# A change to a kernel

A Trainium2 kernel in Tile. Each change is traced through the code before it is run; then its result is given, and at the end why.

## The inputs

From the reference program:

~~~python
D_MODEL = 1024
BATCH = 1
SEQ = 512
DEPTH = 2
N_MIXERS = 4
EPS = 1e-6
Q_BLOCK = 128
D_FF = 4 * D_MODEL
DSA_HEADS = 8
DSA_HEAD_DIM = D_MODEL // DSA_HEADS
IDX_HEADS = 8
IDX_DIM = 64
TOPK_MAX = 256
DSA_IN = 3 * D_MODEL + IDX_HEADS * IDX_DIM + IDX_DIM + IDX_HEADS
CONV_WIDTH = 31
MLA_HEADS = 16
MLA_Q_LORA = 384
MLA_KV_LORA = 256
MLA_NOPE = 64
MLA_ROPE = 32
MLA_V = 64
ROPE_THETA = 10000.0
MLA_IN = MLA_Q_LORA + MLA_KV_LORA + MLA_ROPE
GDN_HEADS = 8
GDN_DK = 128
GDN_DV = 128
GDN_CONV = 4
GDN_CHUNK = 64
GDN_HK = GDN_HEADS * GDN_DK
GDN_HV = GDN_HEADS * GDN_DV
GDN_IN = 2 * GDN_HK + 2 * GDN_HV + 2 * GDN_HEADS
_first_inputs = first_inputs
_narrow_inputs = first_inputs
N_EVEN = (DEPTH + 1) // 2
N_ODD = DEPTH // 2
NORM_EPS = 1e-6
RG_WIDTH = D_MODEL
RG_HEADS = 8
RG_HEAD_DIM = RG_WIDTH // RG_HEADS
RG_CONV = 4
RG_C = 8.0
RG_CONV_LEFT = 2
SC_WIDTH = D_MODEL
SC_CONV = 3
SC_CONV_LEFT = 1
EVEN_IN = 2 * RG_WIDTH + 4 * SC_WIDTH
EVEN_MIX = RG_WIDTH + SC_WIDTH
def setup_inputs(seed=0):
    out = dict(first_inputs(seed))
    for name, value in second_inputs(seed + 1).items():
        if name != "x":
            out[name + "_2"] = value
    return out
def setup_inputs(seed=0):
    import zlib
    import numpy as np
    out = dict(_drawn_inputs(seed))
    spreads = {}
    factors = {'even_norm_post_2': 2.693,
     'rg_conv_b_2': 8.0,
     'rg_gate_b_2': 8.0,
     'odd_norm_post_2': 3.616,
     'gla_norm_g_2': 3.165}
    for name, (base, spread) in spreads.items():
        noise = np.random.default_rng([zlib.crc32(name.encode()), seed]).standard_normal(out[name].shape)
        drawn = base * np.exp(spread * noise) if base else spread * noise
        out[name] = __import__('jax').numpy.asarray(drawn.astype(out[name].dtype))
    for name, factor in factors.items():
        out[name] = (out[name] * factor).astype(out[name].dtype)
    return out
~~~

## The kernel

This version passes the check below. Parts that the changes do not touch are left out, as marked.

~~~python
from contextlib import ExitStack
import concourse.bass as bass
import concourse.tile as tile
from concourse import mybir
from concourse._compat import with_exitstack
F32 = mybir.dt.float32
F32R = mybir.dt.float32r
U32 = mybir.dt.uint32
AF = mybir.ActivationFunctionType
ALU = mybir.AluOpType
PSUM = bass.MemoryType.PSUM
P = 128
NT = 512
KD = 8
EPS = 1e-6
NEG = -1e30
GONE = -3e38
TOPK = 128
TAPS = 31
NF = 64
WIN = 126
STEP = WIN - 30
NDFT = 3 * P + 2 * STEP
XZ = [("x", 0), ("x", 1), ("x", 2)]
# ... lines 25 to 28 left out
VEC = {}
_n = 0
for _name, _w in (
    ("gmix", 16), ("gmlp", 16), ("gfin", 8), ("bpw1", 16), ("bdw", 8),
    ("lng", 8), ("lnb", 8), ("bpw2", 8), ("epre", 8), ("epost", 8), ("rcw", 32), ("rcb", 8),
    ("rgb", 32), ("rlam", 16), ("scw", 24), ("opre", 8), ("opost", 8), ("bgl", 8), ("glg", 2),
    ("ikg", 1), ("ikb", 1), ("wtap", 8 * TAPS),
):
    VEC[_name] = _n
    _n += _w
NVEC = _n
NEED = 16
@with_exitstack
def tile_model(ctx, tc, xT, wall, gwall, vecs, opost, wglr, wdw, dft, out):
    nc = tc.nc
    act, dve, pool, pe = nc.scalar, nc.vector, nc.gpsimd, nc.tensor
    NCH = wall.shape[0]
    ctx.enter_context(tc.manual_schedule())
    const = ctx.enter_context(tc.tile_pool(name="const", bufs=1))
    stage = ctx.enter_context(tc.tile_pool(name="stage", bufs=1))
    ring = ctx.enter_context(tc.tile_pool(name="ring", bufs=1))
    big = ctx.enter_context(tc.tile_pool(name="big", bufs=1))
    ps = ctx.enter_context(tc.tile_pool(name="ps", bufs=1, space=PSUM))
    R = 3
    AHEAD = 4
    RGH, XAB, DCH, HDH, TKH, FIN = 0.7, 6, 2, 1.3, 1.5, 0.8
    PQ = 2
    XCUTS, WCUTS = [(0, 1), (1, 2), (2, 4), (4, 6), (6, 8)], {1: 256, 2: 512, 4: 768, 6: 1024}
    HEAT, NHEAT = 128, 10
    YF = (1, 2)
    YU, YA, YB = (1, 1), (2, 3), (3, 3)
    CUTS = [(dve, 3, 8), (act, 0, 2), (dve, 2, 3)]
    DIRECT, TG = 2, 0.6
    HS = 1
    AT, AV, ATH, ATW = 3, 5, 2, 3
    def psum(tag, name):
        n = {"mm": 3, "a": 2, "b": 2, "c": 1}[tag]
        return ps.tile([P, NT], F32, tag=tag, name=name, bufs=n)
    st = {"split": 0, "dma": 0, "lo": [dve], "own": None, "credit": 0.0, "rot": 0}
    staged, ready = {}, {}
    def dma_to(p):
        while st["dma"] <= min(p, NCH - 1):
            j = st["dma"]
            t = stage.tile([P, 1024], F32, tag="stg", name="stg", bufs=AHEAD)
            nc.sync.dma_start(t, wall[j])
            staged[j] = t
            st["dma"] += 1
    def slot(pool_, n):
        return [pool_.tile([P, 1024], F32R, tag=t, name=t, bufs=n) for t in ("whi", "wlo")]
    def split_to(i):
        while st["split"] <= min(i, NCH - 1):
            c = st["split"]
            dma_to(c + AHEAD - 1)
            src = staged.pop(c)
            own = st["own"](c) if st["own"] else None
            hi, lo = own or slot(ring, R)
            eng = st["lo"][c % len(st["lo"])]
            act.activation(hi, src, AF.Copy)
            eng.tensor_tensor(out=lo, in0=src, in1=hi, op=ALU.subtract)
            ready[c] = (hi, lo)
            st["split"] += 1
    cur = [0]
    def weights(ahead=None):
        i = cur[0]
        cur[0] += 1
        split_to(i + (R - 1 if ahead is None else ahead))
        return ready.pop(i)
    bg = []
    WAIT = 1
    def step(n=1.0):
        if n == "all":
            for g in list(bg):
                try:
                    next(g)
                except StopIteration:
                    bg.remove(g)
            return
        st["credit"] += n
        while st["credit"] >= 1.0 and bg:
            for g in list(bg):
                try:
                    if next(g) == WAIT:
                        continue
                    st["credit"] -= 1.0
                    bg.remove(g)
                    bg.insert(st["rot"], g)
                except StopIteration:
                    bg.remove(g)
                break
            else:
                break
        if not bg:
            st["credit"] = 0.0
    def drain():
        while bg:
            step()
    def mac(o, hi, lo, k, w, xh, xl, first, last, ns=slice(0, NT)):
        pe.matmul(o, lhsT=hi[:, w], rhs=xh[:, k, ns], start=first, stop=False)
        pe.matmul(o, lhsT=hi[:, w], rhs=xl[:, k, ns], start=False, stop=False)
        pe.matmul(o, lhsT=lo[:, w], rhs=xh[:, k, ns], start=False, stop=last)
    def chunk(o, xh, xl, hook=0, wt=None, ks=range(KD), ns=slice(0, NT)):
        hi, lo = wt or weights()
        for k in ks:
            mac(o, hi, lo, k, slice(k * P, (k + 1) * P), xh, xl, k == 0, k == KD - 1, ns)
            if k % 2 and hook:
                step(hook)
    HALVES = [slice(0, 64), slice(64, P)]
    HT = [slice(0, NT // 2), slice(NT // 2, NT)]
    def kouter2(xh, xl, lag, feed, after, tick=lambda: None, finish=None):
# ... lines 138 to 140 left out
        def part(half, k, n):
            hi, lo = wp[k]
            w = slice((n % 2) * 256, (n % 2) * 256 + 256)
            mac(outs[half][n // 2][:, w], hi, lo, k, slice(n * P, (n + 1) * P), xh, xl, k == 0 and n % 2 == 0, k == KD - 1 and n % 2 == 1, HT[half])
        for s in range(KD + lag):
            if s < KD:
                wp[s] = weights(0)
            for half, k in ((0, s), (1, s - lag)):
                if not 0 <= k < KD:
                    continue
                feed(half, k)
# ... lines 152 to 165 left out
    vec = const.tile([P, NVEC], F32, name="vec")
    nc.sync.dma_start(vec[:, :NEED], vecs[:, :NEED])
    def V(name, i=0, n=1):
        o = VEC[name] + i
        return vec[:, o:o + n]
    warm = const.tile([P, 1], F32, name="warm")
    dve.memset(warm, 0.0)
    act.activation(warm, warm, AF.Copy)
    h = big.tile([P, KD, NT], F32, name="h")
    XH = big.tile([P, KD, NT], F32R, name="XH")
    XL = big.tile([P, KD, NT], F32R, name="XL")
    w01 = [stage.tile([P, 1024], F32, tag="stg", name="stg", bufs=AHEAD) for c in range(2)]
    at = 0
# ... lines 179 to 185 left out
    rs = const.tile([P, NT], F32, name="rs")
# ... lines 187 to 191 left out
    ident = const.tile([P, P], F32, name="ident")
    dve.memset(ident, 1.0)
    pool.affine_select(ident, ident, pattern=[[-1, P]], compare_op=ALU.is_equal, fill=0.0, base=0, channel_multiplier=1)
    onesc = const.tile([P, 1], F32, name="onesc")
    dve.memset(onesc, 1.0 / 1024)
    eps = const.tile([P, 1], F32, name="eps")
# ... lines 198 to 200 left out
    rs2 = const.tile([P, NT], F32, name="rs2")
    sacc = const.tile([P, NT], F32, name="sacc")
    sacc2 = const.tile([P, NT], F32, name="sacc2")
    tmp_pool = [None]
    def tmp(name="t"):
        return tmp_pool[0].tile([P, NT], F32, tag="t", name=name, bufs=tmp_pool[1])
    def operand(k, g, ts=slice(0, NT), eng=dve):
        act.activation(XH[:, k, ts], h[:, k, ts], AF.Copy, scale=g)
        if eng is pool:
            t = tmp("hg")
            pool.tensor_scalar(t[:, ts], h[:, k, ts], g, None, op0=ALU.mult)
            pool.tensor_tensor(out=XL[:, k, ts], in0=t[:, ts], in1=XH[:, k, ts], op=ALU.subtract)
        else:
            dve.scalar_tensor_tensor(XL[:, k, ts], h[:, k, ts], g, XH[:, k, ts].bitcast(F32), op0=ALU.mult, op1=ALU.subtract)
    def add_sq(k, src, acc, scale=1.0, eng=pool):
        if k == 0:
            act.activation(acc, src, AF.Square, scale=scale)
        else:
            t = tmp("sq")[:, :src.shape[-1]]
            act.activation(t, src, AF.Square, scale=scale)
            eng.tensor_tensor(out=acc, in0=acc, in1=t, op=ALU.add)
    def prime(func):
        act.activation(warm, warm, func)
    def means(m, acc, col, scale_col, js=range(4)):
        for j in js:
            pe.matmul(m[:, col + j:col + j + 1], lhsT=acc[:, j * P:(j + 1) * P], rhs=scale_col, start=True, stop=True)
    def spread(dst, cols, js=range(4), tag="c"):
        b = psum(tag, "spread")
        for j in js:
            pe.transpose(b[:, j * P:(j + 1) * P], cols[:, j:j + 1].to_broadcast([P, P]), ident)
        s = slice(js[0] * P, (js[-1] + 1) * P)
        act.activation(dst[:, s], b[:, s], AF.Copy)
    def small(name):
        return const.tile([P, 4], F32, tag="small", name=name, bufs=6)
    def rsqrt_cols(dst, src):
        s = small("sd")
        n = src.shape[-1]
        act.activation(s[:, :n], src, AF.Sqrt, bias=eps)
        dve.reciprocal(dst, s[:, :n])
    rc = const.tile([P, 4], F32, name="rc")
    def stats(acc):
        m = psum("c", "mean")
        means(m, acc, 0, onesc)
        rsqrt_cols(rc, m[:, 0:4])
    def new_h(k, g):
        operand(k, g)
        add_sq(k, h[:, k, :], sacc)
    def split(dh, dl, src):
        act.activation(dh, src, AF.Copy)
        dve.tensor_tensor(out=dl, in0=src, in1=dh, op=ALU.subtract)
    with ExitStack() as d1:
        dp = d1.enter_context(tc.tile_pool(name="dsa", bufs=1))
        tmp_pool[:] = [dp, 5]
        kT = dp.tile([P, 8, NT], F32, name="kT")
        vS = dp.tile([P, 4, 1024], F32, name="vS")
        mb = [dp.tile([P, (j + 1) * P], F32, name=f"mb{j}") for j in range(4)]
        rT = dp.tile([P, 4], F32, name="rT")
        wiT = dp.tile([P, 4, 8], F32, name="wiT")
        ones64 = dp.tile([64, 64], F32, name="ones64")
# ... lines 260 to 263 left out
        at = 0
# ... lines 265 to 272 left out
        cur[0] = st["split"] = 2
        d2 = ExitStack()
        pre = d2.enter_context(tc.tile_pool(name="pre", bufs=1))
        qi = pre.tile([P, 8, NT], F32R, name="qi")
        qf = pre.tile([P, 4, NT], F32, name="qf")
        score = [None] + [pre.tile([P, (j + 1) * P], F32, name=f"score{j}") for j in range(1, 4)]
        work = [None] + [pre.tile([P, (j + 1) * P], F32, name=f"work{j}") for j in range(1, 4)]
        kiH = pre.tile([P, NT], F32R, name="kiH")
        kiL = pre.tile([P, NT], F32R, name="kiL")
        m8 = pre.tile([P, 8], F32, name="m8")
        kw = pre.tile([P, NT], F32, name="kw")
# ... lines 284 to 301 left out
        def qsplit(m):
            for i, (a, b) in enumerate((HALVES, HALVES[::-1])):
                act.activation(qi[a, 2 * m + i, :], qf[a, m, :], AF.Copy)
                dve.tensor_tensor(out=qi[b, 2 * m + i, :], in0=qf[a, m, :], in1=qi[a, 2 * m + i, :].bitcast(F32), op=ALU.subtract)
# ... lines 306 to 368 left out
        bg.extend(index(j) for j in range(1, 4))
# ... lines 370 to 392 left out
        ap = d1.enter_context(tc.tile_pool(name="att", bufs=1))
        OH = ap.tile([P, KD, NT], F32R, name="OH")
        OL = ap.tile([P, KD, NT], F32R, name="OL")
        sc = 128 ** -0.5
        heads = []
        def attend():
# ... lines 399 to 401 left out
            def logits(u):
# ... lines 403 to 407 left out
                mx = ap.tile([P, 1], F32, tag="mx", name="mx", bufs=4)
                dve.tensor_tensor_reduce(lm[:, :w], l[:, :w], mb[j], 1.0, GONE, op0=ALU.add, op1=ALU.max, accum_out=mx)
                nm = ap.tile([P, 1], F32, tag="nm", name="nm", bufs=4)
                dve.tensor_scalar(nm, mx, -sc, None, op0=ALU.mult)
                pr = ap.tile([P, NT], F32, tag="pr", name="pr", bufs=AT + 1)
                sm = ap.tile([P, 1], F32, tag="sm", name="sm", bufs=4)
                act.activation(pr[:, :w], lm[:, :w], AF.Exp, scale=sc, bias=nm, accum_out=sm)
                ri = ap.tile([P, 1], F32, tag="ri", name="ri", bufs=4)
# ... lines 416 to 418 left out
            def transp(u):
                hd, j = u
                pr = live[u]
                t = psum("b", "pT")
                for s in range(j + 1):
                    pe.transpose(t[:, s * P:(s + 1) * P], pr[:, s * P:(s + 1) * P], ident)
                pt = ap.tile([P, NT], F32, tag="pt", name="pt", bufs=AV - AT + 1)
                act.activation(pt[:, :(j + 1) * P], t[:, :(j + 1) * P], AF.Copy)
                live[u] = pt
            def pv(u):
                hd, j = u
                pt = live.pop(u)
                if j == 1:
                    onow[hd] = psum("c", "o")
                    pv((hd, 0))
                o = onow[hd]
                for s in range(j + 1):
                    pe.matmul(o[:, j * P:(j + 1) * P], lhsT=vS[:, s, hd * P:(hd + 1) * P], rhs=pt[:, s * P:(s + 1) * P], start=s == 0, stop=s == j)
                if j == 3:
                    split(OH[:, hd, :], OL[:, hd, :], o)
                    heads.append(hd)
# ... lines 440 to 452 left out
        for m in range(8):
            o = psum("mm", "q")
            chunk(o, XH, XL, hook=ATH if m else 0)
            q = dp.tile([P, NT], F32, tag="q", name="q", bufs=3)
# ... lines 457 to 460 left out
        def need(k):
            while k not in heads:
                step()
# ... lines 464 to 489 left out
    def mlp(after, halves=False):
        with ExitStack() as e:
            mp = e.enter_context(tc.tile_pool(name="mlp", bufs=1))
            tmp_pool[:] = [mp, 8]
            UH = mp.tile([P, KD, NT], F32R, name="UH")
            UL = mp.tile([P, KD, NT], F32R, name="UL")
            acc = mp.tile([P, KD, NT], F32, name="acc")
            ones = mp.tile([P, P], F32R, name="ones")
            sh = mp.tile([P, NT], F32R, name="sh")
            sl = mp.tile([P, NT], F32R, name="sl")
# ... lines 500 to 545 left out
    with ExitStack() as e:
        cp = e.enter_context(tc.tile_pool(name="conv", bufs=1))
        tmp_pool[:] = [cp, 6]
        y = cp.tile([P, KD, NT], F32, name="y")
        cd = cp.tile([P, NDFT], F32, name="cd")
# ... lines 551 to 557 left out
        WC = DIRECT * P
        Wf = [cp.tile([P, 1024 - WC], F32, name=f"Wf{i}") for i in range(2)]
        sS = cp.tile([P, NT], F32, name="sS")
        E1 = cp.tile([P, NT], F32, name="E1")
        dsum = sacc2
        ones128 = cp.tile([P, P], F32, name="ones128")
        pool.memset(ones128, 1.0 / P)
        ud = [cp.tile([P, TAPS - 1 + NT], F32, name=f"ud{m}") for m in range(DIRECT)]
        for t in ud:
            pool.memset(t[:, 0:TAPS - 1], 0.0)
        def first():
# ... lines 569 to 575 left out
            for i in range(2):
# ... lines 577 to 581 left out
                yield
        def centre(m, ts, last=False):
            ym = y[:, m, ts]
            dve.tensor_tensor(out=ym, in0=ym, in1=sS[:, ts], op=ALU.subtract)
            eng = dve if last else pool
            if m == DIRECT:
                act.activation(dsum[:, ts], ym, AF.Copy)
                act.activation(sacc[:, ts], ym, AF.Square)
            else:
                eng.tensor_tensor(out=dsum[:, ts], in0=dsum[:, ts], in1=ym, op=ALU.add)
                t = tmp("sq")
                act.activation(t[:, ts], ym, AF.Square)
                eng.tensor_tensor(out=sacc[:, ts], in0=sacc[:, ts], in1=t[:, ts], op=ALU.add)
        def conv(m, u, half, lag=0):
# ... lines 596 to 598 left out
            NW = 3 * P
# ... lines 600 to 602 left out
            uT = cp.tile([WIN, NW], F32, tag="uT", name="uT", bufs=2)
# ... lines 604 to 610 left out
            for i in range(2):
                q = cp.tile([P, NW], F32, tag="pq", name="pq", bufs=4)
# ... lines 613 to 659 left out
        def gate_half(m, o, ts=slice(0, NT)):
            w = ts.stop - ts.start
            t2 = tmp("t2")
            dve.tensor_tensor(out=t2[:, :w], in0=o[:, :w], in1=rs[:, ts], op=ALU.mult)
            sg = tmp("sg")
            act.activation(sg[:, :w], t2[:, :w], AF.Sigmoid, bias=V("bpw1", 8 + m))
            sgs[m] = sg
        def lin_half(m, o, ts=slice(0, NT), half=None):
# ... lines 668 to 670 left out
            if not half and m >= DIRECT:
                ud.append(cp.tile([P, TAPS - 1 + NT], F32, tag="u", name="u", bufs=4))
# ... lines 673 to 679 left out
        rc2 = cp.tile([P, 4], F32, name="rc2")
# ... lines 681 to 718 left out
        PACE = (2, 1)
        norms = [norm(0), norm(1)]
        def ln_a(m, ts):
            ym = y[:, m, ts]
            dve.tensor_tensor(out=ym, in0=ym, in1=rs2[:, ts], op=ALU.mult)
            dve.tensor_tensor(out=ym, in0=ym, in1=E1[:, ts], op=ALU.subtract)
        def ln_b(m, ts):
            ym = y[:, m, ts]
            z = tmp("z")
            sg = tmp("sg")
            act.activation(sg[:, ts], ym, AF.Sigmoid, scale=V("lng", m), bias=V("lnb", m))
            act.activation(z[:, ts], ym, AF.Identity, scale=V("lng", m), bias=V("lnb", m))
            zz[m] = (z, sg)
        def ln_c(m, ts):
            z, sg = zz[m]
            dve.tensor_tensor(out=z[:, ts], in0=z[:, ts], in1=sg[:, ts], op=ALU.mult)
        def ln_d(m, ts):
            z, sg = zz.pop(m)
            act.activation(XH[:, m, ts], z[:, ts], AF.Copy)
            eng = pool if m % 2 else dve
            eng.tensor_tensor(out=XL[:, m, ts], in0=z[:, ts], in1=XH[:, m, ts], op=ALU.subtract)
        sgs = {}
        st["lo"] = [pool]
        for c in range(10):
# ... lines 743 to 751 left out
            if c >= 2:
                while wait:
                    f, mm, oo = wait.pop(0)
                    f(mm, oo)
# ... lines 756 to 773 left out
        def advance(half, k):
            while fed[half] <= min(k + 2, KD - 1):
                if half in started:
                    next(norms[half], None)
                else:
                    step("all")
        outs = [None, None]
        def finish(half, n, o):
            for q in (n - 1, n):
                w = slice((q % 2) * 256, (q % 2) * 256 + 256)
                hn = h[:, q, HT[half]]
                dve.scalar_tensor_tensor(hn, o[:, w], V("bpw2", q), hn, op0=ALU.add, op1=ALU.add)
                operand(q, V("gmlp", 8 + q), HT[half], dve if q % 2 else pool)
        def after(half, k, outs):
            if (half, k) == (0, 0):
                split_to(c0 + 16 + 7)
            elif (half, k) == (1, 0):
                st["own"] = None
                st["lo"] = [dve]
            elif half and k in (5, 6):
                split_to(c0 + 16 + 3 + k)
        kouter2(XH, XL, 5, advance, after, lambda: step("all"), finish)
    gfe = const.tile([P, 8], F32, name="gfe")
    dve.tensor_tensor(out=gfe, in0=V("gfin", 0, 8), in1=V("epre", 0, 8), op=ALU.mult)
    def after_last(m):
        operand(m, gfe[:, m:m + 1])
        add_sq(m, h[:, m, :], sacc)
        add_sq(m, h[:, m, :], sacc2, scale=V("gfin", m))
    mlp(after_last, True)
    with ExitStack() as e:
        ep = e.enter_context(tc.tile_pool(name="even", bufs=1))
        tmp_pool[:] = [ep, 6]
        sz = ep.tile([P, KD, NT], F32, name="sz")
        yb = ep.tile([P, KD, NT], F32, name="yb")
        rq = ep.tile([P, NT], F32, name="rq")
        cx = ep.tile([P, 16], F32, name="cx")
        ncx = ep.tile([P, 16], F32, name="ncx")
        e2 = ExitStack()
        gp = e2.enter_context(tc.tile_pool(name="rg", bufs=1))
        def softplus_neg():
            lam = V("rlam", 0, 16)
            al = gp.tile([P, 16], F32, name="al")
            act.activation(al, lam, AF.Abs)
            ex = gp.tile([P, 16], F32, name="ex")
            act.activation(ex, al, AF.Exp, scale=-1.0)
            de = gp.tile([P, 16], F32, name="de")
            dve.tensor_scalar(de, ex, 2.0, None, op0=ALU.add)
            dve.reciprocal(de, de)
            s = gp.tile([P, 16], F32, name="s1")
            dve.tensor_tensor(out=s, in0=ex, in1=de, op=ALU.mult)
            s2 = gp.tile([P, 16], F32, name="s2")
            dve.tensor_tensor(out=s2, in0=s, in1=s, op=ALU.mult)
            pl = gp.tile([P, 16], F32, name="pl")
# ... lines 827 to 831 left out
            mn = gp.tile([P, 16], F32, name="mn")
# ... lines 833 to 836 left out
        def comb_a():
            m = psum("c", "mean")
            means(m, sacc, 0, onesc)
            means(m, sacc2, 4, onesc)
            rsqrt_cols(rc, m[:, 0:4])
            t, r2 = small("t"), small("r2")
            dve.tensor_tensor(out=t, in0=rc, in1=rc, op=ALU.mult)
            dve.tensor_tensor(out=t, in0=m[:, 4:8], in1=t, op=ALU.mult)
            rsqrt_cols(r2, t)
            dve.tensor_tensor(out=r2, in0=r2, in1=rc, op=ALU.mult)
            comb["r2"] = r2
        comb = {}
        def comb_b():
            spread(rs2, comb["r2"])
            spread(rs, rc, tag="b")
            pool.tensor_tensor(out=rq, in0=rs2, in1=rs2, op=ALU.mult)
        xas, zas, gw = {}, set(), {}
        def gate_split():
            t = gw.pop("st")
            wh = gp.tile([P, 1024], F32R, tag="gwh", name="gwh", bufs=1)
            wl = gp.tile([P, 1024], F32R, tag="gwl", name="gwl", bufs=1)
            act.activation(wh, t, AF.Copy)
            pool.tensor_tensor(out=wl, in0=t, in1=wh, op=ALU.subtract)
            gw["w"] = (wh, wl)
        def gate_load(g):
            t = gp.tile([P, 1024], F32, tag="gst", name="gst", bufs=1)
            nc.sync.dma_start(t, gwall[g])
            gw["st"] = t
        def rg(m):
# ... lines 866 to 868 left out
            u = gp.tile([P, NT], F32, tag="ua", name="ua", bufs=2)
# ... lines 870 to 874 left out
            uh = gp.tile([P, NT], F32R, tag="uah", name="uah", bufs=2)
            ul = gp.tile([P, NT], F32R, tag="ual", name="ual", bufs=2)
# ... lines 877 to 881 left out
            for d in range(2):
                for g in range(2):
# ... lines 884 to 889 left out
                    s = gp.tile([P, NT], F32, tag="ri", name="ri", bufs=5)
# ... lines 891 to 903 left out
            for d in range(2):
                t = gp.tile([P, NT], F32, tag="th", name="th", bufs=2)
# ... lines 906 to 909 left out
            for d in range(2):
                a = gp.tile([P, NT], F32, tag="aa", name="aa", bufs=2)
# ... lines 912 to 916 left out
            for d in range(2):
                act.activation(th[d], th[d], AF.Sqrt)
                dve.tensor_tensor(out=th[d], in0=si[d, 1], in1=th[d], op=ALU.mult)
                hh = gp.tile([P, NT], F32, tag="hh", name="hh", bufs=2)
# ... lines 921 to 946 left out
        def put_xa(m, o):
            xa = gp.tile([P, NT + 3], F32, tag="xa", name="xa", bufs=XAB)
            pool.memset(xa[:, 0:2], 0.0)
            pool.memset(xa[:, NT + 2:], 0.0)
            dve.tensor_tensor(out=xa[:, 2:NT + 2], in0=o, in1=rs2, op=ALU.mult)
            xas[m] = xa
            bg.append(rg(m))
        def do_za(m):
            o = psum("mm" if m else "a", "za")
            chunk(o, XH, XL, hook=RGH)
            dve.tensor_tensor(out=sz[:, m, :], in0=o, in1=rs2, op=ALU.mult)
            zas.add(m)
        for kind, m in XZ:
            (do_xa if kind == "x" else do_za)(m)
        for m in range(8):
# ... lines 962 to 969 left out
            cpad = ep.tile([P, NT + 2], F32, tag="cpad", name="cpad", bufs=2)
# ... lines 971 to 985 left out
            def to_x(n):
                for _, k in zip(range(n), early):
                    split(XH[:, k, :], XL[:, k, :], yb[:, k, :])
# ... lines 989 to 1002 left out
        for m in range(8):
# ... lines 1004 to 1006 left out
            if m == 1:
                drain()
                e2.close()
                wp2 = e.enter_context(tc.tile_pool(name="wo2", bufs=1))
                fp = e.enter_context(tc.tile_pool(name="wo", bufs=1))
                BH = fp.tile([P, KD, NT], F32R, name="BH")
                BL = fp.tile([P, KD, NT], F32R, name="BL")
# ... lines 1014 to 1016 left out
        def add_a(m, o, ts):
            a = acc[:, m, ts]
            dve.tensor_tensor(out=a, in0=o, in1=a, op=ALU.add)
            add_sq(m, a, sacc[:, ts], eng=dve if m == 7 else pool)
# ... lines 1021 to 1031 left out
        def norm_a(half):
            js = range(2 * half, 2 * half + 2)
            mt = psum("b", "mean")
            means(mt, sacc, 0, onesc, js)
            rsqrt_cols(rc[:, js[0]:js[1] + 1], mt[:, js[0]:js[1] + 1])
        def norm_b(half):
            spread(rs, rc, range(2 * half, 2 * half + 2), "b")
        def next_x(m, ts):
            t = tmp("yn")
            dve.scalar_tensor_tensor(t[:, ts], acc[:, m, ts], V("epost", m), rs[:, ts], op0=ALU.mult, op1=ALU.mult)
            dve.tensor_tensor(out=h[:, m, ts], in0=h[:, m, ts], in1=t[:, ts], op=ALU.add)
        def next_op(m, ts):
            operand(m, V("opre", m), ts)
            add_sq(m, h[:, m, ts], sacc[:, ts])
        fed = [0, 0]
        def feed(half, k):
            while fed[half] <= min(k + 1, KD - 1):
                i = fed[half]
                if i == 0:
                    next_x(0, HT[half])
                if i + 1 < KD:
                    next_x(i + 1, HT[half])
                next_op(i, HT[half])
                fed[half] += 1
# ... lines 1056 to 1073 left out
        def after(half, k, outs):
# ... lines 1075 to 1084 left out
            if half and k == KD - 2:
# ... lines 1086 to 1088 left out
                odd["op"] = eo.enter_context(tc.tile_pool(name="odd", bufs=1))
                odd["e2"] = ExitStack()
                odd["gp"] = odd["e2"].enter_context(tc.tile_pool(name="gla", bufs=1))
                odd["qs"] = [ExitStack(), ExitStack()]
                for i in (1, 0):
                    qp = odd["qs"][i].enter_context(tc.tile_pool(name=f"qk{i}", bufs=1, side="right"))
                    odd[i] = [qp.tile([P, 4, NT], F32, name=f"{n}{i}") for n in ("qk", "qkb")]
                raw(0, outs)
        tk = []
        def tick():
            tk.append(1)
            if len(tk) == 7:
                feed(0, 2)
                feed(0, 3)
                norm_b(1)
                feed(1, 0)
        def raw(half, outs):
            for q in range(4):
                dst = odd[q % 2][0][:, 2 * (q // 2):2 * (q // 2) + 2, HT[half]]
                src = outs[half][q].rearrange("p (a b) -> p a b", a=2)
                if q % 2:
                    dve.tensor_copy(dst, src)
                else:
                    act.activation(dst, src, AF.Copy)
        raw(1, kouter2(XH, XL, 3, feed, after, tick))
    with eo as e:
        op, e2, gp = odd["op"], odd["e2"], odd["gp"]
        tmp_pool[:] = [op, 6]
        vS = gp.tile([P, 4, 1024], F32, name="vS2")
        def qkt(hd, back, key):
            return odd[hd // 2][back][:, 2 * key + hd % 2, :]
        lrT = sacc2
        rT = gp.tile([P, 4], F32, name="rT2")
        e3 = ExitStack()
        dec = e3.enter_context(tc.tile_pool(name="dec", bufs=1))
        wgf = dec.tile([P, 2, NT], F32, name="wgf")
        nc.sync.dma_start(wgf, wglr)
        rst = rs2
        pool.memset(rst, 1.0)
        pool.memset(rst.rearrange("p (a b) -> p a b", a=4)[:, :, 0:1], 0.0)
        mk = []
        Sm = []
        for d in range(2):
            mf = gp.tile([P, P], F32, name=f"mf{d}")
            pool.memset(mf, 1.0)
            s = 1 if d == 0 else -1
            pool.affine_select(mf, mf, pattern=[[s, P]], compare_op=ALU.is_ge, fill=0.0, base=0, channel_multiplier=-s)
            mk.append(mf.bitcast(U32)[:, None, :].to_broadcast([P, 4, P]))
            t = gp.tile([P, 4, P], F32, name=f"Sm{d}")
            pool.memset(t, 0.0)
            Sm.append(t)
        ones256 = gp.tile([P, 1], F32, name="ones256")
        pool.memset(ones256, 1.0 / 256)
        lro = psum("mm", "lr")
        hi, lo = weights()
        for k in range(KD):
            ks = slice(k * P, (k + 1) * P)
            if k:
                pe.matmul(lro[0:96], lhsT=hi[:, k * P:k * P + 96], rhs=XL[:, k, :], start=False, stop=False)
            pe.matmul(lro, lhsT=hi[:, ks], rhs=XH[:, k, :], start=k == 0, stop=k == KD - 1)
            if not k:
                pe.matmul(lro[0:96], lhsT=hi[:, 0:96], rhs=XL[:, k, :], start=False, stop=False)
        wg = dec.tile([P, 2, NT], F32R, name="wg")
        act.activation(wg, wgf, AF.Copy)
        dve.tensor_tensor(out=wg[64:96], in0=wgf[64:96], in1=wg[64:96].bitcast(F32), op=ALU.subtract)
        stats(sacc)
        act.activation(rT, rc, AF.Copy)
        GA = 1.0 / 16
        E = {}
        gam = {}
        qs = 128 ** -0.5
        lrs = dec.tile([P, NT], F32R, name="lrs")
        nb = dec.tile([P, 8], F32, name="nb")
        pool.tensor_scalar(nb, V("bgl", 0, 8), -1.0, None, op0=ALU.mult)
        la, ex = {}, {}
        def decays():
            spread(rs, rc)
            dve.tensor_tensor(out=lrT, in0=lro, in1=rs, op=ALU.mult)
            act.activation(lrs, lrT, AF.Copy)
            dve.tensor_tensor(out=lrs[32:64], in0=lrT[32:64], in1=lrs[32:64].bitcast(F32), op=ALU.subtract)
            for hd in range(4):
                for key in range(2):
                    t = qkt(hd, 0, key)
                    pool.tensor_tensor(out=t, in0=t, in1=rs, op=ALU.mult)
            yield
            yield
            both = [(hd, d) for hd in range(4) for d in (1, 0)]
            for hd, d in both:
                z = psum("b", "z")
                pe.matmul(z, lhsT=wg[:, d, hd * P:(hd + 1) * P], rhs=lrs, start=True, stop=True)
                b = V("bgl", d * 4 + hd)
                az = dec.tile([P, NT], F32, name=f"ex{hd}{d}")
                t = dec.tile([P, NT], F32, name=f"la{hd}{d}")
                dve.tensor_scalar(t, z, b, 0.0, op0=ALU.add, op1=ALU.min)
                dve.scalar_tensor_tensor(az, t, 2.0, z, op0=ALU.mult, op1=ALU.subtract)
                act.activation(az, az, AF.Exp, bias=nb[:, d * 4 + hd:d * 4 + hd + 1])
                la[hd, d], ex[hd, d] = t, az
                yield
            for hd, d in both:
                c, l = ex[hd, d], la[hd, d]
                act.activation(c, c, AF.Ln, bias=1.0)
                dve.tensor_tensor(out=l, in0=l, in1=c, op=ALU.subtract)
                if d == 0:
                    dve.tensor_tensor_scan(c, rst, l, 0.0, op0=ALU.mult, op1=ALU.add)
                else:
                    dve.tensor_tensor_scan(c[:, ::-1], rst, l[:, ::-1], 0.0, op0=ALU.mult, op1=ALU.add)
                C4 = c.rearrange("p (a b) -> p a b", a=4)
                mid = C4[:, :, 63:64] if d == 0 else C4[:, :, 64:65]
                tot = C4[:, :, 127:128] if d == 0 else C4[:, :, 0:1]
                gm = gp.tile([P, 4], F32, name=f"gm{hd}{d}")
                dve.tensor_tensor(out=gm, in0=tot[:, :, 0], in1=mid[:, :, 0], op=ALU.subtract)
                if d == 0:
                    dve.tensor_tensor(out=gm[:, 0:3], in0=gm[:, 0:3], in1=mid[:, 1:4, 0], op=ALU.add)
                else:
                    dve.tensor_tensor(out=gm[:, 1:4], in0=gm[:, 1:4], in1=mid[:, 0:3, 0], op=ALU.add)
                gam[hd, d] = gm
                dve.tensor_tensor(out=l.rearrange("p (a b) -> p a b", a=4), in0=C4, in1=mid.to_broadcast([P, 4, P]), op=ALU.subtract)
                yield
            for hd, d in both:
                c, l = ex[hd, d], la[hd, d]
                dst = qkt(hd, d, 0), qkt(hd, d, 1)
                act.activation(gam[hd, d], gam[hd, d], AF.Exp, scale=GA)
                act.activation(c, l, AF.Exp, scale=GA)
                act.activation(l, l, AF.Exp, scale=-GA)
                dve.scalar_tensor_tensor(dst[0], qkt(hd, 0, 0), qs, c, op0=ALU.mult, op1=ALU.mult)
                pool.tensor_tensor(out=dst[1], in0=qkt(hd, 0, 1), in1=l, op=ALU.mult)
                E[hd, d] = dst
                yield
        def head(hd):
            while len(live) == 2:
                yield WAIT
            live.append(hd)
            U = {}
            for d in range(2):
                qt, kt = E[hd, d]
                s = psum("b", "gsc")
                for p in range(4):
                    pp = slice(p * P, (p + 1) * P)
                    pe.matmul(s[:, pp], lhsT=kt[:, pp], rhs=qt[:, pp], start=True, stop=True)
                dve.copy_predicated(Sm[d], mk[d], s.rearrange("p (a b) -> p a b", a=4))
            Sc = hp.tile([P, 4, P], F32, tag="Sc", name="Sc", bufs=2)
            pool.tensor_tensor(out=Sc, in0=Sm[0], in1=Sm[1], op=ALU.add)
            yield
            while kb:
                yield WAIT
            kb.append(hd)
            order = [list(range(3)), list(range(3, 0, -1))]
            kts = []
            for d in range(2):
# ... lines 1238 to 1242 left out
                k_ = hp.tile([P, NT], F32, tag="kTs", name="kTs", bufs=3)
# ... lines 1244 to 1248 left out
            Z = [None, None]
            for i in range(3):
# ... lines 1251 to 1254 left out
                for d in range(2):
# ... lines 1256 to 1258 left out
                    zt = hp.tile([P, 256], F32, tag="Z", name="Z", bufs=4)
# ... lines 1260 to 1265 left out
                    ut = hp.tile([P, 256], F32, tag="U", name="U", bufs=12)
# ... lines 1267 to 1305 left out
            yield
            while 2 * hd + 1 not in sr:
                yield WAIT
            on = []
# ... lines 1310 to 1324 left out
        live = []
        sr = {}
        bg.append(decays())
        st["lo"] = [pool]
        for g in range(2):
            acc = [psum(t, f"v{i}") for i, t in enumerate(("mm", "b", "b", "c") if g else ("mm", "mm", "a", "a"))]
            for c in range(4):
                hi, lo = weights()
                for kk in range(2):
# ... lines 1334 to 1336 left out
                    for t in range(4):
                        xs = slice(t * P, (t + 1) * P)
                        pe.matmul(acc[t], lhsT=XH[:, k, xs], rhs=wh, start=k == 0, stop=False)
                        pe.matmul(acc[t], lhsT=XH[:, k, xs], rhs=wl, start=False, stop=False)
                        pe.matmul(acc[t], lhsT=XL[:, k, xs], rhs=wh, start=False, stop=k == KD - 1)
                    step(DCH)
            for t in range(4):
                dst = vS[:, t, g * 512:(g + 1) * 512]
                if t % 2:
                    dve.tensor_scalar(dst, acc[t], rT[:, t:t + 1], None, op0=ALU.mult)
                else:
                    act.activation(dst, acc[t], AF.Copy, scale=rT[:, t:t + 1])
        drain()
        st["lo"] = [dve]
        e3.close()
        e4 = ExitStack()
        hp = e4.enter_context(tc.tile_pool(name="heads", bufs=1))
        bg.extend(head(i) for i in range(4))
        st["rot"] = 1
        ready_k = []
        free_k = [-1]
        def tosplit():
            for m in range(8):
                while m not in done or free_k[0] < m:
                    yield WAIT
                split(XH[:, m, :], XL[:, m, :], sr[m])
                ready_k.append(m)
                yield
        def turn(m):
            t = psum("mm", "hT")
            for b in range(4):
                bs = slice(b * P, (b + 1) * P)
                pe.transpose(t[:, bs], h[:, m, bs], ident)
            act.activation(h[:, m, :], t, AF.Copy)
        for m in range(8):
# ... lines 1372 to 1383 left out
            sg = hp.tile([P, NT], F32, tag="sr", name="sr", bufs=8)
# ... lines 1385 to 1392 left out
        def mac_t(o, wt, k, t, n=slice(0, NT)):
            hi, lo = wt
            w = slice((k % 2) * NT + n.start, (k % 2) * NT + n.stop)
            xs = slice(t * P, (t + 1) * P)
            pe.matmul(o, lhsT=XH[:, k, xs], rhs=hi[:, w], start=k == 0, stop=False)
            pe.matmul(o, lhsT=XH[:, k, xs], rhs=lo[:, w], start=False, stop=False)
            pe.matmul(o, lhsT=XL[:, k, xs], rhs=hi[:, w], start=False, stop=k == KD - 1)
# ... lines 1400 to 1403 left out
        for k in range(KD - 2):
            while k not in ready_k:
                step()
            if k == 1:
# ... lines 1408 to 1410 left out
                lp = odd["qs"][0].enter_context(tc.tile_pool(name="late", bufs=1, side="right"))
# ... lines 1412 to 1431 left out
        yp = e2.enter_context(tc.tile_pool(name="yout", bufs=1))
        yo = yp.tile([P, 4, 1024], F32, name="yo")
        junk = yp.tile([P, NT], F32, name="junk")
        ssq = yp.tile([P, 4, 4], F32, name="ssq")
        def evac(t, i, o, c0, c1):
            act.activation(junk[:, :c1 - c0], o, AF.Square, accum_out=ssq[:, t, i:i + 1])
            dve.tensor_tensor(out=yo[:, t, c0:c1], in0=o, in1=gob[c0 // NT][:, c0 % NT:c0 % NT + c1 - c0], op=ALU.mult)
        def partial(t, i):
            s = ssq[:, t, :]
            if i:
                dve.scalar_tensor_tensor(s[:, 0:1], s[:, i:i + 1], 1.0 / 1024, s[:, 0:1], op0=ALU.mult, op1=ALU.add)
            else:
                dve.tensor_scalar(s[:, 0:1], s[:, 0:1], 1.0 / 1024, EPS, op0=ALU.mult, op1=ALU.add)
# ... lines 1445 to 1458 left out
        both = [(dve, 4, 8), (dve, 0, 4)]
# ... lines 1460 to 1486 left out
def _dft():
    import numpy as np
    f = np.arange(NF)
    ang = lambda j: 2.0 * np.pi * ((np.asarray(j)[:, None] * f[None, :]) % WIN) / WIN
    t = np.zeros((P, NDFT), np.float64)
    s = ang(np.arange(WIN))
    t[:WIN, 0:P] = np.concatenate([np.cos(s), -np.sin(s)], axis=1)
    j = ang(np.arange(TAPS))
    t[:TAPS, P:2 * P] = np.concatenate([np.cos(j)] * 2, axis=1)
    t[:TAPS, 2 * P:3 * P] = np.concatenate([np.sin(j)] * 2, axis=1)
    c = np.where((f == 0) | (f == NF - 1), 1.0, 2.0)[:, None] / WIN
    i = ang(np.arange(STEP)).T
    t[:, 3 * P:3 * P + STEP] = np.concatenate([c * np.cos(i), -c * np.sin(i)])
    t[:, 3 * P + STEP:] = np.concatenate([-c * np.sin(i), -c * np.cos(i)])
    return t.astype(np.float32)
def _layout(a):
# ... lines 1503 to 1505 left out
    def cols(w, c0, c1):
        for c in range(c0, c1, P):
            chunks.append(w[:, c:c + P].reshape(KD, P, P).transpose(1, 0, 2).reshape(P, 1024))
    def rows(w, c0, c1):
        for c in range(c0, c1, 512):
            for k in range(0, KD, 2):
                chunks.append(w[k * P:(k + 2) * P, c:c + 512].reshape(2, P, 512).transpose(1, 0, 2).reshape(P, 1024))
    def mlp(i):
        w1, w2 = f("mlp_w1")[i], f("mlp_w2")[i]
        for g in range(4):
            cols(w1, g * 1024, (g + 1) * 1024)
            cols(w2[g * 1024:(g + 1) * 1024], 0, 1024)
# ... lines 1518 to 1525 left out
    def krows(w):
        for k in range(KD):
            chunks.append(w[k * P:(k + 1) * P, :1024])
# ... lines 1529 to 1553 left out
    wall = np.ascontiguousarray(np.stack(chunks))
    vec = np.zeros((P, NVEC), np.float32)
    def put(name, v):
        v = np.asarray(v).reshape(-1, P).T
        vec[:, VEC[name]:VEC[name] + v.shape[1]] = v
# ... lines 1559 to 1567 left out
    put("epost", f("even_norm_post_2")[0])
    put("rcw", f("rg_conv_w_2")[0].reshape(4, KD, P).transpose(1, 0, 2))
    put("rcb", f("rg_conv_b_2")[0])
    put("rgb", f("rg_gate_b_2")[0].transpose(2, 0, 1, 3))
    put("rlam", f("rg_lambda_2")[0].reshape(2, KD, P).transpose(1, 0, 2))
    put("scw", f("sc_conv_w_2")[0].reshape(3, KD, P).transpose(1, 0, 2))
    put("opre", f("odd_norm_pre_2")[0])
    put("opost", f("odd_norm_post_2")[0])
    put("bgl", f("gla_b_gate_2")[0])
    put("glg", f("gla_norm_g_2")[0])
    vec[0:64, VEC["ikg"]] = f("dsa_idx_k_g")[0]
    vec[0:64, VEC["ikb"]] = f("dsa_idx_k_b")[0]
    put("wtap", f("conv_w_dw")[0].reshape(TAPS, KD, P).transpose(1, 0, 2))
    x = f("x")[0]
    gw = f("rg_gate_w_2")[0]
    wg = np.zeros((4, 2, 16, 2, 512), np.float32)
    for d in range(2):
        wg[:, d, :, d] = f("gla_w_gate_lr_2")[0][d]
    wg = wg.reshape(P, 2, 512)
    return {
        "xT": np.ascontiguousarray(x.T.reshape(KD, P, NT).transpose(1, 0, 2)),
        "wall": wall,
        "gwall": np.ascontiguousarray(np.stack([gw[:, :, 2 * g:2 * g + 2].transpose(3, 2, 0, 1, 4).reshape(P, 1024) for g in range(4)])),
        "vecs": vec,
        "opost": np.ascontiguousarray(np.broadcast_to(f("odd_norm_post_2")[0].reshape(1, 1024), (P, 1024))),
        "wdw": np.ascontiguousarray(f("conv_w_dw")[0]),
        "dft": _dft(),
        "wglr": wg,
    }
def kernel(**inputs):
    import numpy as _np
    import concourse.bacc as _bacc
    import concourse.tile as _tile
    from concourse import mybir as _mybir
    from concourse.bass_utils import run_bass_kernel_spmd as _run
    arrays = _layout(inputs)
    nc = _bacc.Bacc("TRN2", target_bir_lowering=False, num_devices=1)
    args = {n: nc.dram_tensor(n, a.shape, _mybir.dt.from_np(a.dtype), kind="ExternalInput").ap() for n, a in arrays.items()}
    args["out"] = nc.dram_tensor("out", (P, 4, 1024), F32, kind="ExternalOutput").ap()
    with _tile.TileContext(nc) as tc:
        tile_model(tc, **args)
    r = _run(nc, [arrays], core_ids=[0])
    y = r.results[0]["out"]
    return _np.ascontiguousarray(y.transpose(1, 0, 2)).reshape(1, NT, KD * P)
~~~

## The check

Each version is built for the chip and then run in the instruction-level simulator with its race detector on. The run must end, and the outputs must be finite and agree with the reference within bounds. A version can fail by a data race, a semaphore race, a deadlock, NaN or inf, wrong values, a read of memory that it has not written, or a refusal by the build. The simulator fills memory that was never written with NaN and refuses most reads of bytes that still belong to an earlier tile. Tile gives a tile its slot at its first write; tiles of one tag take their slots in the order in which the code first writes them, while other ready work may be reordered; a deadlock over slots is found when the kernel is built. The race detector takes semaphore waits and drains, with what follows from them, as order. Queue order serves between TensorE's matmuls and transposes, except in the row-tile case below; on another engine it does not order a compute instruction's write after an earlier compute instruction's read, whatever the distance. It also counts as data races, when nothing orders them, two engines on one PSUM bank and 32-partition quadrant, reads included; two matmuls from different row tiles of one tiling mode into one bank and quadrant; and two Pool instructions in which different Q7 cores both read or both write the same 16 partitions, the cores being counted from each operand's start partition. A wait on an engine's compute instruction covers its earlier compute instructions. Most reads of SBUF or PSUM bytes last written under another tensor's name are refused, padding included.

## Change 1, to the kernel above

~~~diff
--- before.py
+++ after.py
@@ -39,7 +39,7 @@
 NVEC = _n
 NEED = 16
 @with_exitstack
-def tile_model(ctx, tc, xT, wall, gwall, vecs, opost, wglr, wdw, dft, out):
+def tile_model(ctx, tc, xT, wall, gwall, vecs, opost, wglr, bglr, wdw, dft, out):
     nc = tc.nc
     act, dve, pool, pe = nc.scalar, nc.vector, nc.gpsimd, nc.tensor
     NCH = wall.shape[0]
@@ -1121,12 +1121,14 @@
         rT = gp.tile([P, 4], F32, name="rT2")
         e3 = ExitStack()
         dec = e3.enter_context(tc.tile_pool(name="dec", bufs=1))
-        wgf = dec.tile([P, 2, NT], F32, name="wgf")
-        nc.sync.dma_start(wgf, wglr)
-        rst = rs2
-        pool.memset(rst, 1.0)
-        pool.memset(rst.rearrange("p (a b) -> p a b", a=4)[:, :, 0:1], 0.0)
+        wgf = [dec.tile([P, NT], F32, tag="ex", name="ex", bufs=8) for d in range(2)]
+        for d in range(2):
+            nc.sync.dma_start(wgf[d], wglr[:, d, :])
+        bgf = rs2
+        nc.sync.dma_start(bgf, bglr)
         mk = []
+        cum = []
+        MID, END = (63, 64), (127, 0)
         Sm = []
         for d in range(2):
             mf = gp.tile([P, P], F32, name=f"mf{d}")
@@ -1134,6 +1136,11 @@
             s = 1 if d == 0 else -1
             pool.affine_select(mf, mf, pattern=[[s, P]], compare_op=ALU.is_ge, fill=0.0, base=0, channel_multiplier=-s)
             mk.append(mf.bitcast(U32)[:, None, :].to_broadcast([P, 4, P]))
+            t = dec.tile([P, P], F32, name=f"cum{d}")
+            c = mf[:, MID[d]:MID[d] + 1]
+            pool.tensor_tensor(out=t, in0=mf, in1=c.to_broadcast([P, P]), op=ALU.subtract)
+            pool.tensor_copy(t[:, MID[d]:MID[d] + 1], c)
+            cum.append(t)
             t = gp.tile([P, 4, P], F32, name=f"Sm{d}")
             pool.memset(t, 0.0)
             Sm.append(t)
@@ -1149,8 +1156,15 @@
             if not k:
                 pe.matmul(lro[0:96], lhsT=hi[:, 0:96], rhs=XL[:, k, :], start=False, stop=False)
         wg = dec.tile([P, 2, NT], F32R, name="wg")
-        act.activation(wg, wgf, AF.Copy)
-        dve.tensor_tensor(out=wg[64:96], in0=wgf[64:96], in1=wg[64:96].bitcast(F32), op=ALU.subtract)
+        for d in range(2):
+            act.activation(wg[:, d, :], wgf[d], AF.Copy)
+            dve.tensor_tensor(out=wg[64:96, d, :], in0=wgf[d][64:96], in1=wg[64:96, d, :].bitcast(F32), op=ALU.subtract)
+        bgr = dec.tile([P, NT], F32R, name="bgr")
+        act.activation(bgr, bgf, AF.Copy)
+        for a in (32, 96):
+            dve.tensor_tensor(out=bgr[a:a + 32], in0=bgf[a:a + 32], in1=bgr[a:a + 32].bitcast(F32), op=ALU.subtract)
+        one = dec.tile([P, P], F32R, name="one")
+        act.activation(one, onesc.to_broadcast([P, P]), AF.Copy, scale=1024.0)
         stats(sacc)
         act.activation(rT, rc, AF.Copy)
         GA = 1.0 / 16
@@ -1158,9 +1172,8 @@
         gam = {}
         qs = 128 ** -0.5
         lrs = dec.tile([P, NT], F32R, name="lrs")
-        nb = dec.tile([P, 8], F32, name="nb")
-        pool.tensor_scalar(nb, V("bgl", 0, 8), -1.0, None, op0=ALU.mult)
         la, ex = {}, {}
+        vdone = []
         def decays():
             spread(rs, rc)
             dve.tensor_tensor(out=lrT, in0=lro, in1=rs, op=ALU.mult)
@@ -1172,48 +1185,49 @@
                     pool.tensor_tensor(out=t, in0=t, in1=rs, op=ALU.mult)
             yield
             yield
-            both = [(hd, d) for hd in range(4) for d in (1, 0)]
-            for hd, d in both:
+            tiles = [(t, d) for t in range(4) for d in (1, 0)]
+            for t, d in tiles:
                 z = psum("b", "z")
-                pe.matmul(z, lhsT=wg[:, d, hd * P:(hd + 1) * P], rhs=lrs, start=True, stop=True)
-                b = V("bgl", d * 4 + hd)
-                az = dec.tile([P, NT], F32, name=f"ex{hd}{d}")
-                t = dec.tile([P, NT], F32, name=f"la{hd}{d}")
-                dve.tensor_scalar(t, z, b, 0.0, op0=ALU.add, op1=ALU.min)
-                dve.scalar_tensor_tensor(az, t, 2.0, z, op0=ALU.mult, op1=ALU.subtract)
-                act.activation(az, az, AF.Exp, bias=nb[:, d * 4 + hd:d * 4 + hd + 1])
-                la[hd, d], ex[hd, d] = t, az
-                yield
-            for hd, d in both:
-                c, l = ex[hd, d], la[hd, d]
-                act.activation(c, c, AF.Ln, bias=1.0)
-                dve.tensor_tensor(out=l, in0=l, in1=c, op=ALU.subtract)
-                if d == 0:
-                    dve.tensor_tensor_scan(c, rst, l, 0.0, op0=ALU.mult, op1=ALU.add)
-                else:
-                    dve.tensor_tensor_scan(c[:, ::-1], rst, l[:, ::-1], 0.0, op0=ALU.mult, op1=ALU.add)
-                C4 = c.rearrange("p (a b) -> p a b", a=4)
-                mid = C4[:, :, 63:64] if d == 0 else C4[:, :, 64:65]
-                tot = C4[:, :, 127:128] if d == 0 else C4[:, :, 0:1]
-                gm = gp.tile([P, 4], F32, name=f"gm{hd}{d}")
-                dve.tensor_tensor(out=gm, in0=tot[:, :, 0], in1=mid[:, :, 0], op=ALU.subtract)
-                if d == 0:
-                    dve.tensor_tensor(out=gm[:, 0:3], in0=gm[:, 0:3], in1=mid[:, 1:4, 0], op=ALU.add)
-                else:
-                    dve.tensor_tensor(out=gm[:, 1:4], in0=gm[:, 1:4], in1=mid[:, 0:3, 0], op=ALU.add)
-                gam[hd, d] = gm
-                dve.tensor_tensor(out=l.rearrange("p (a b) -> p a b", a=4), in0=C4, in1=mid.to_broadcast([P, 4, P]), op=ALU.subtract)
-                yield
-            for hd, d in both:
-                c, l = ex[hd, d], la[hd, d]
-                dst = qkt(hd, d, 0), qkt(hd, d, 1)
-                act.activation(gam[hd, d], gam[hd, d], AF.Exp, scale=GA)
-                act.activation(c, l, AF.Exp, scale=GA)
-                act.activation(l, l, AF.Exp, scale=-GA)
-                dve.scalar_tensor_tensor(dst[0], qkt(hd, 0, 0), qs, c, op0=ALU.mult, op1=ALU.mult)
-                pool.tensor_tensor(out=dst[1], in0=qkt(hd, 0, 1), in1=l, op=ALU.mult)
-                E[hd, d] = dst
-                yield
+                pe.matmul(z, lhsT=lrs[:, t * P:(t + 1) * P], rhs=wg[:, d, :], start=True, stop=False)
+                pe.matmul(z, lhsT=one[HALVES[d], :], rhs=bgr[HALVES[d], :], start=False, stop=True)
+                az = dec.tile([P, NT], F32, tag="ex", name="ex", bufs=8)
+                l = dec.tile([P, NT], F32, name=f"la{t}{d}")
+                act.activation(az, z, AF.Abs)
+                dve.tensor_scalar(l, z, -1.0, 0.0, op0=ALU.mult, op1=ALU.max)
+                act.activation(az, az, AF.Exp, scale=-1.0)
+                la[t, d], ex[t, d] = l, az
+                yield
+            for i, (t, d) in enumerate(tiles):
+                act.activation(ex[t, d], ex[t, d], AF.Ln, bias=1.0)
+                dve.tensor_tensor(out=la[t, d], in0=la[t, d], in1=ex[t, d], op=ALU.add)
+                if i % 2:
+                    yield
+            while not vdone:
+                yield
+            for hd in range(4):
+                for d in (1, 0):
+                    c = psum("a", "cum")
+                    for t in range(4):
+                        pe.matmul(c[:, t * P:(t + 1) * P], lhsT=la[t, d][:, hd * P:(hd + 1) * P], rhs=cum[d], start=True, stop=True)
+                    C4 = c.rearrange("p (a b) -> p a b", a=4)
+                    mid, end = slice(MID[d], MID[d] + 1), slice(END[d], END[d] + 1)
+                    here, there = (slice(0, 3), slice(1, 4))[::1 if d == 0 else -1]
+                    gm = gp.tile([P, 4], F32, name=f"gm{hd}{d}")
+                    act.activation(gm, C4[:, :, end].rearrange("p a b -> p (a b)"), AF.Copy)
+                    dve.tensor_tensor(out=gm[:, here], in0=gm[:, here], in1=C4[:, there, MID[d]], op=ALU.add)
+                    gam[hd, d] = gm
+                    eq = dec.tile([P, NT], F32, tag="ex", name="ex", bufs=8)
+                    ek = dec.tile([P, NT], F32, tag="ex", name="ex", bufs=8)
+                    act.activation(eq, c, AF.Exp, scale=-GA)
+                    act.activation(ek, c, AF.Exp, scale=GA)
+                    act.activation(gm, gm, AF.Exp, scale=-GA)
+                    dve.memset(eq.rearrange("p (a b) -> p a b", a=4)[:, :, mid], 1.0)
+                    pool.memset(ek.rearrange("p (a b) -> p a b", a=4)[:, :, mid], 1.0)
+                    dst = qkt(hd, d, 0), qkt(hd, d, 1)
+                    dve.scalar_tensor_tensor(dst[0], qkt(hd, 0, 0), qs, eq, op0=ALU.mult, op1=ALU.mult)
+                    pool.tensor_tensor(out=dst[1], in0=qkt(hd, 0, 1), in1=ek, op=ALU.mult)
+                    E[hd, d] = dst
+                    yield
         def head(hd):
             while len(live) == 2:
                 yield WAIT
@@ -1325,7 +1339,6 @@
         live = []
         sr = {}
         bg.append(decays())
-        st["lo"] = [pool]
         for g in range(2):
             acc = [psum(t, f"v{i}") for i, t in enumerate(("mm", "b", "b", "c") if g else ("mm", "mm", "a", "a"))]
             for c in range(4):
@@ -1346,8 +1359,8 @@
                     dve.tensor_scalar(dst, acc[t], rT[:, t:t + 1], None, op0=ALU.mult)
                 else:
                     act.activation(dst, acc[t], AF.Copy, scale=rT[:, t:t + 1])
+            vdone.append(g)
         drain()
-        st["lo"] = [dve]
         e3.close()
         e4 = ExitStack()
         hp = e4.enter_context(tc.tile_pool(name="heads", bufs=1))
@@ -1584,6 +1597,9 @@
     for d in range(2):
         wg[:, d, :, d] = f("gla_w_gate_lr_2")[0][d]
     wg = wg.reshape(P, 2, 512)
+    bg = np.zeros((2, 2, 32, 512), np.float32)
+    bg[:, :, 0] = f("gla_b_gate_2")[0].reshape(2, 1, 512)
+    bg = bg.reshape(P, 512)
     return {
         "xT": np.ascontiguousarray(x.T.reshape(KD, P, NT).transpose(1, 0, 2)),
         "wall": wall,
@@ -1593,6 +1609,7 @@
         "wdw": np.ascontiguousarray(f("conv_w_dw")[0]),
         "dft": _dft(),
         "wglr": wg,
+        "bglr": bg,
     }
 def kernel(**inputs):
     import numpy as _np
~~~

### Trace

1. Hunks in order.
- Signature: `bglr` is added.
- Setup: `wgf` becomes two [P, NT] tiles of tag `ex` (8 bufs), each filled by DMA. `bgf = rs2` is filled by DMA, and the `rst` memsets go.
- Mask loop: `cum0`/`cum1` [P, P] are made on Pool from `mf`.
- Weights: `wg` is split per `d`; `bgr` and `one` (F32R) are new.
- `nb` is removed and `vdone` is added.
- `decays`: z becomes token-major with a bias matmul, and the scans become matmuls into tag `a`. Tag `ex` also serves `az`, `eq`, `ek`.
- Both `st["lo"]` settings are removed. `vdone.append(g)` comes after evacuation.
- `_layout`: `bg` of (2,2,32,512) becomes `bglr` [128, 512].

2. Are the host bias rows where the matmul expects them? The partition is 64d + 32h + r, and only r = 0 is filled. Bias d therefore sits at partitions 64d and 64d+32. `bgr` is a rounded copy, then `for a in (32, 96)` replaces those quadrants by value minus rounded value. `one[HALVES[d], :]` covers 0:64 for d=0 and 64:128 for d=1, so it sums high and low parts. `one` is 1/1024 × 1024 = 1 exactly. Channel order is 512 = 4 heads × 128, matching `hd * P` and the old `d * 4 + hd` columns. The values agree. `args` is built from `arrays`, so `bglr` reaches the signature.

3. Does `bgf = rs2` clobber a live value? The old code overwrote the same tile with `rst`, whose printed reader was the scan, now gone. Lines of `head` are left out and are not guessed at. The DMA fills all of rs2 before the ACT and DVE reads, under the same tensor name. Earlier readers of rs2 precede it in program order, and Tile tracks that write after read.

4. z: `lhsT=lrs[:, t*P:(t+1)*P]`, K=128, M=128; `rhs=wg[:, d, :]`, N=512, one bank. The output is [token, channel]; contraction rows are unchanged, since only the operand roles were swapped. Then comes the bias matmul with K=64, start=False.
Is this second matmul ordered after the first? Both target one bank. The first uses the whole array and the second a 64-row tile inside it. The stated conflict is between different row tiles of one tiling mode; here the modes differ and the rows overlap. Do bias matmuls of d=1 (rows 64:128) and d=0 (rows 0:64) meet in one bank? `tiles` alternates 1, 0 and tag `b` has two banks, so d=1 and d=0 take alternate banks. Reuse of a bank also waits for its ACT and DVE readers. No pair of 64-row tiles shares a bank unordered. The full-then-64 pair stays a small residual: the Trainium skill does not discuss order across a mode switch.

5. Accumulate bits: the first matmul with start=True covers all 128 partitions × 512 columns, and the second writes the same area, so it adds everywhere, as the Trainium skill's page on PSUM describes for a matmul without `first_mm`.

6. Readers of z: `act.activation(az, z, AF.Abs)` and `dve.tensor_scalar(l, z, ...)`, two engines on one bank. Tile's bank tracker serializes same-bank pairs of two engines within a tensor. The same holds for `c`, read by ACT three times and by DVE in the `gm` add. Each DVE instruction has one PSUM input.

7. Formula: l = max(-z, 0) + ln(1+exp(-|z|)) = -logsigmoid(z), the old value negated. The later exponentials flip their scale: eq uses -GA, ek +GA, gm -GA. The signs match.

8. cum: for d=0 `mf[j,i]` = 1 where i ≥ j, an inclusive forward sum; for d=1 it is 1 where j ≥ i. Subtracting column 63 or 64 gives C(i) - C(mid), the old centred value. Column mid is then overwritten by `c`, so it yields C(mid) itself. Old scans restarted at each 128 block, as the block matmuls do.
For d=0, gm[0:3] = C(127)-C(63) + next block's C(63). For d=1 the reversed pair gives here=1:4, there=0:3, with end 0. Both equal the old sums. The mid columns of eq and ek are set to 1.0 after gm has taken C(mid) from PSUM. Before that, ek at mid holds exp(C(mid)/16), a sum over 64 tokens; overflow needs C near 1400, about 22 per token, which is implausible.

9. Shape of `C4[:, :, end].rearrange("p a b -> p (a b)")`: [P,4,1] becomes [P,4], with a step of 128 and b of size one. Merging a unit dimension is harmless geometrically; the rest is builder behaviour. `C4[:, there, MID[d]]` is [P,3], matching `gm[:, here]`.

10. cum matmuls: `la[t, d][:, hd*P:...]` is [token, 128 channels], moving `cum[d]` [token, 128]. Output is [channel, token] in columns t*P. Four groups, each start and stop, sit in disjoint columns of one bank; a later start clears bits only, so earlier data remains. Both operands are F32.

11. PSUM rotation and generator trips. In g=0 accumulators hold mm, mm, a, a, and `lro` holds the third mm until next 1. Steps: 4 chunks × 2 × DCH 2 = 16 nexts. Nexts 1-2 do setup, 3-10 the eight z, 11-14 the Ln pairs, 15-16 idle on `while not vdone`. So every z is finished before g=1 takes b, b. `vdone.append(0)` follows evacuation of a, a, so the first `psum("a", "cum")` at next 17 finds them released in program order. g=1 uses mm, b, b, c, never `a`; nexts 17-24 emit the eight heads, and `drain` ends the generator. No spin remains, since `vdone` is nonempty by drain.

12. Slots of tag `ex`: wgf take two, az 1-6 the other six, and az 7-8 need wgf released. Its readers are the `wg` copy and subtraction, emitted earlier. The first `eq` reuses az 0, whose last reader is the `la` add. eq/ek then reuse slots freed by the DVE and Pool products. No wait points forward.

13. In-place order: (1, 0) writes `qkt(hd,1,*)` from `qkt(hd,0,*)` first, then overwrites the latter. That is correct. Pool on `cum`: tensor_tensor, then tensor_copy on one column; all operands start at partition 0, so each Q7 core keeps its own partitions, and the write after write is tracked. Pool touches no PSUM: ek's memset is SBUF.

14. Space in `dec`: removed 4096 + 32 bytes; added cum 1024, bgr 2048, one 512. It shrinks by 544.

15. `st["lo"]`: both settings go, leaving the earlier engine for the low split. The partly hidden earlier settings are DVE or Pool; either computes the same subtraction.

16. Weighing: the values, bank turns, slots and waits all close. The riskiest new access is the 64-row bias matmul accumulating on a 128-row one in the same bank; the alternation `for d in (1, 0)` over two `b` banks closes the row-tile conflict. The unit-dimension rearrange is a lesser doubt. The forecast is a pass.

Verdict before the run: it passes the check (chance of passing: 82 in 100).

### Result

The version passed the check. It also gave the right result on a Trainium2 chip.

## Why change 1 passed

A near version deadlocked:

~~~text
DeadlockException: Deadlock detected!
Tile stg_12945 (needed by I-12946, InstDMACopy from kernel.py::73) is waiting for a slot of tag 'stg' (without tag= or offset=, a tile's tag is its name) of pool 'stage' (bufs=4); all of that tag's slots are held by stg_12651, stg_12713, stg_12767, stg_12847.
Tile cum_12805 (needed by I-12806, InstMatmult from kernel.py::1211) is waiting for a slot of tag 'a' of pool 'ps' (bufs=2); all of that tag's slots are held by v2_12586, v3_12587.
If the tiles on a line above must be live at the same time, raise bufs= for their tag or give some of them another tag.
  line 1624, in kernel: with _tile.TileContext(nc) as tc:
~~~

From that version to this one:

~~~diff
--- before.py
+++ after.py
@@ -115,5 +115,4 @@
                 except StopIteration:
                     bg.remove(g)
-                    import sys; print("END", g.__name__, "chunk", cur[0], file=sys.stderr)
                 break
             else:
@@ -122,8 +121,6 @@
             st["credit"] = 0.0
     def drain():
-        n=0
         while bg:
-            step(); n+=1
-        import sys; print("DRAIN at chunk",cur[0],"steps",n,file=sys.stderr)
+            step()
     def mac(o, hi, lo, k, w, xh, xl, first, last, ns=slice(0, NT)):
         pe.matmul(o, lhsT=hi[:, w], rhs=xh[:, k, ns], start=first, stop=False)
@@ -1177,4 +1174,5 @@
         lrs = dec.tile([P, NT], F32R, name="lrs")
         la, ex = {}, {}
+        vdone = []
         def decays():
             spread(rs, rc)
@@ -1205,4 +1203,6 @@
                 if i % 2:
                     yield
+            while not vdone:
+                yield
             for hd in range(4):
                 for d in (1, 0):
@@ -1360,6 +1360,6 @@
                 else:
                     act.activation(dst, acc[t], AF.Copy, scale=rT[:, t:t + 1])
+            vdone.append(g)
         drain()
-        st["lo"] = [dve]
         e3.close()
         e4 = ExitStack()
~~~

The place most likely to break is the new `c = psum("a", "cum")`. In g=0, `acc` takes `("mm", "mm", "a", "a")`, so v2 and v3 hold both buffers of tag `a` until the evacuation loop after the chunks. `decays()` gets 4 × 2 × `DCH` = 16 nexts in g=0: 2 for setup, 8 for z, 4 for the Ln pairs, leaving two.

In the near version, next 15, inside the last `step(DCH)`, goes straight to the cum matmul. The cum readers on ACT and DVE are then written before the v evacuations on those same engines. The cum tile waits for v2 or v3, whose release waits behind the cum readers. The message names this: `cum_12805` waits for tag `a`, held by `v2_12586, v3_12587`. The stalled `stg` tile is likely a consequence, since the splits that free it use the same engines.

Here `while not vdone: yield` idles through nexts 15 and 16, and `vdone.append(g)` stands after the evacuations. Next 17 falls in g=1, whose tags are mm, b, b, c, so `a` is free. The slot and first-write order rule comes from the check's text and the message, the counts from the code.

The trace in hindsight. The forecast was right, and step 11 decided it: it counted 16 nexts, placed the two idle ones on `while not vdone`, and found tag `a` released at next 17. It did not say that without the wait the build deadlocks.

One detail of step 11 is false: "`drain` ends the generator". The eight (hd, d) pairs, four heads in two directions and not the "eight heads" of the trace, take nexts 17 to 24, and g=1 supplies 17 to 32, so next 25 ends it inside g=1.

The pass settles for the checker the mode-switch doubt of step 4 and the rearrange doubt of step 9. The right result on the chip is separate evidence and shows no harm from either there. Step 15 rested on left-out lines, and step 3 partly so.

To carry over. When a background generator gains a PSUM tile of a tag that the foreground accumulators hold, count its nexts and check that none of its tiles of that tag is first written while those accumulators hold all of the tag's slots, ahead of the code that evacuates them.
